# A change to a kernel

A Trainium2 kernel in Tile. Each change is traced through the code before it is run; then its result is given, and at the end why.

## The inputs

From the reference program:

~~~python
D_MODEL = 1024
BATCH = 1
SEQ = 256
DEPTH = 1
MEM_LEN = 256
MOBA_HEADS = 8
MOBA_HEAD_DIM = 64
MOBA_BLOCK = 256
MOBA_TOPK = 3
MOBA_Q_CHUNK = 32
RET_HEADS = 4
RET_QK_DIM = 128
RET_V_DIM = 128
RET_CHUNK = 128
ROPE_BASE = 10000.0
MEM_HEADS = 4
MEM_HEAD_DIM = 128
REL_BUCKETS = 32
REL_MAX_DIST = 2048
D_FF = 2816
CONV_WIDTH = 3
EPS = 1e-6
NEG_INF = -1e30
MOBA_W = MOBA_HEADS * MOBA_HEAD_DIM
RET_QK_W = RET_HEADS * RET_QK_DIM
RET_V_W = RET_HEADS * RET_V_DIM
MEM_W = MEM_HEADS * MEM_HEAD_DIM
IN_SIZES = (MOBA_W, MOBA_W, MOBA_W, RET_QK_W, RET_QK_W, RET_V_W, RET_V_W, MEM_W, D_MODEL, D_MODEL, D_MODEL)
IN_SPLIT_AT = tuple(int(s) for s in np.cumsum(IN_SIZES)[:-1])
D_IN = int(sum(IN_SIZES))
kernel_name = "hybrid_moba_retention_memory_block"
_drawn_inputs = setup_inputs
def setup_inputs(seed: int = 0) -> dict:
    key = jax.random.key(seed)
    ks = jax.random.split(key, 18)
    f32 = jnp.float32
    L = DEPTH
    def dense(k, shape, fan_in):
        return jax.random.normal(k, shape, f32) * fan_in ** -0.5
    def gain(k, shape):
        return 1.0 + 0.02 * jax.random.normal(k, shape, f32)
    return {
        "x": jax.random.normal(ks[0], (BATCH, SEQ, D_MODEL), f32),
        "mem": jax.random.normal(ks[1], (BATCH, MEM_LEN, D_MODEL), f32),
        "g_mix": gain(ks[2], (L, D_MODEL)),
        "w_in": dense(ks[3], (L, D_MODEL, D_IN), D_MODEL),
        "rel_bias": 0.5 * jax.random.normal(ks[4], (REL_BUCKETS, MOBA_HEADS), f32),
        "ret_gn_gain": gain(ks[5], (L, RET_V_W)),
        "g_mem": gain(ks[6], (L, D_MODEL)),
        "w_mem_kv": dense(ks[7], (L, D_MODEL, 2 * MEM_W), D_MODEL),
        "w_br_attn": dense(ks[8], (L, MOBA_W, D_MODEL), MOBA_W),
        "w_br_ret": dense(ks[9], (L, RET_V_W, D_MODEL), RET_V_W),
        "w_br_mem": dense(ks[10], (L, MEM_W, D_MODEL), MEM_W),
        "w_out": dense(ks[11], (L, D_MODEL, D_MODEL), D_MODEL),
        "g_ffn": gain(ks[12], (L, D_MODEL)),
        "w_up": dense(ks[13], (L, D_MODEL, 2 * D_FF), D_MODEL),
        "conv_w": dense(ks[14], (L, CONV_WIDTH, 2 * D_FF), CONV_WIDTH),
        "conv_b": 0.02 * jax.random.normal(ks[15], (L, 2 * D_FF), f32),
        "w_down": dense(ks[16], (L, D_FF, D_MODEL), D_FF),
        "g_final": gain(ks[17], (D_MODEL,)),
    }
def setup_inputs(seed=0):
    import zlib
    import numpy as np
    out = dict(_drawn_inputs(seed))
    spreads = {}
    factors = {'g_mix': 3.677,
     'ret_gn_gain': 7.899,
     'g_mem': 8.0,
     'g_ffn': 13.132,
     'conv_b': 12.597,
     'g_final': 8.229,
     'rel_bias': 2.822}
    for name, (base, spread) in spreads.items():
        noise = np.random.default_rng([zlib.crc32(name.encode()), seed]).standard_normal(out[name].shape)
        drawn = base * np.exp(spread * noise) if base else spread * noise
        out[name] = jnp.asarray(drawn.astype(out[name].dtype))
    for name, factor in factors.items():
        out[name] = (out[name] * factor).astype(out[name].dtype)
    return out
~~~

## The kernel

This version passes the check below.

~~~python
from collections import defaultdict
from contextlib import ExitStack
import numpy as np
import concourse.bass as bass
import concourse.tile as tile
from concourse import mybir
from concourse._compat import with_exitstack
FT = mybir.dt.float32
FR = mybir.dt.float32r
AF = mybir.ActivationFunctionType
OP = mybir.AluOpType
AX = mybir.AxisListType
P = 128
D = 1024
T = 256
KD = D // P
DFF = 2816
NF = DFF // P
EPS = 1e-6
NEG = -1e30
G_MEM, G_FFN, CONV_W, CONV_B = 0, 8, 16, 16 + 3 * 2 * NF
NPAR = CONV_B + 2 * NF
C_ID, C_COS, C_SIN, C_DEC, C_QIN, C_KOUT = 0, 128, 384, 640, 1152, 1664
NCONST = 1668
NREL = 384
NQ = 150
LA = 3
WARM = 16
PASSES = ((0, 0), (0, 1), (1, 0))
DEFER = 4
LAST = 3
@with_exitstack
def block_kernel(ctx, tc, w, xt, mt, xr, mr, par, cst, onehot, relb, gng, gfin, out):
    nc = tc.nc
    pool = lambda name, **k: ctx.enter_context(tc.tile_pool(name=name, bufs=1, **k))
    consts = pool("consts")
    rawp = pool("raw")
    wsp = pool("wsplit")
    act = pool("act")
    psp = pool("ps", space=bass.MemoryType.PSUM)
    dram = pool("dram", space=bass.MemoryType.DRAM)
    mixes = ExitStack()
    mix = mixes.enter_context(tc.tile_pool(name="mix", bufs=1))
    ctx.enter_context(tc.manual_schedule())
    def mm_ps():
        return psp.tile([P, 512], FT, name="mm", bufs=3)
    def s_ps():
        return psp.tile([P, 512], FT, name="sps", bufs=2)
    def t_ps():
        return psp.tile([P, 512], FT, name="tps", bufs=2)
    def y_ps():
        return psp.tile([P, 512], FT, name="yps", bufs=1)
    def raw8():
        return rawp.tile([P, 2048], FT, name="raw", bufs=4)
    def big8():
        return act.tile([P, 8 + 2048], FT, name="big8", bufs=2)
    def act16():
        return act.tile([P, 2, KD, T], FR, name="act16", bufs=2)
    def w2():
        return act.tile([P, 512], FT, name="w2", bufs=8)
    def qk_tile():
        return mix.tile([P, 4, T], FT, name="qk", bufs=2)
    def v_tile():
        return mix.tile([P, 2, 512], FT, name="vv", bufs=3)
    def yt_tile():
        return mix.tile([P, 2, 4, T], FR, name="yt", bufs=4)
    def kt(a):
        return a.rearrange("p (k t) -> p k t", t=T)
    def kt2(a):
        return a.rearrange("p (t d) -> p t d", d=D)
    def heads(a):
        return a.rearrange("p (h c) -> p h c", c=P)
    def bc2(a):
        return a[:, None, :].to_broadcast([P, 2, T])
    works = defaultdict(list)
    def at(p, fn, *args):
        works[p].append((fn, args))
    def tick():
        for fn, args in works.pop(count["used"] - 1, ()):
            fn(*args)
    raws, pieces = [], []
    count = {"used": 0}
    def load_ahead(n):
        while len(raws) < min(n, NQ // 2):
            raws.append(raw8())
            nc.sync.dma_start(raws[-1], w[len(raws) - 1])
    def piece_tiles():
        pieces.append((wsp.tile([P, 1024], FR, name="whi", bufs=4),
                       wsp.tile([P, 1024], FR, name="wlo", bufs=4)))
    def split_cols(q, a, b):
        hi, lo = pieces[q]
        r = raws[q // 2][:, 1024 * (q % 2) + a:1024 * (q % 2) + b]
        nc.scalar.copy(hi[:, a:b], r)
        nc.vector.tensor_tensor(out=lo[:, a:b], in0=r, in1=hi[:, a:b].bitcast(FT), op=OP.subtract)
    def piece():
        while len(pieces) < min(NQ, count["used"] + 1 + LA):
            q = len(pieces)
            load_ahead(q // 2 + 3)
            piece_tiles()
            split_cols(q, 0, 1024)
        count["used"] += 1
        return pieces[count["used"] - 1]
    def split_to(dst, s, src):
        nc.scalar.copy(dst[:, 0, s], src)
        nc.vector.tensor_tensor(out=dst[:, 1, s], in0=src, in1=dst[:, 0, s].bitcast(FT), op=OP.subtract)
    def proj_b(src, evac):
        ps = [mm_ps(), mm_ps()]
        for i in range(4):
            hi, lo = piece()
            for kk in range(2):
                k = 2 * i + kk
                wh, wl = hi[:, 512 * kk:512 * kk + 512], lo[:, 512 * kk:512 * kk + 512]
                for t in range(2):
                    xh, xl = src[:, 0, k, P * t:P * t + P], src[:, 1, k, P * t:P * t + P]
                    nc.tensor.matmul(ps[t], xh, wh, start=(k == 0), stop=False)
                    nc.tensor.matmul(ps[t], xl, wh, start=False, stop=False)
                    nc.tensor.matmul(ps[t], xh, wl, start=False, stop=(k == KD - 1))
            tick()
        for t in range(2):
            evac(t, ps[t])
    def unit(p, hi, lo, o, step, src, nk):
        order = [(k, a, b) for k in range(nk - 2) for a, b in PASSES]
        order += [(k, a, 0) for k in (nk - 2, nk - 1) for a in (0, 1)] + [(k, 0, 1) for k in (nk - 2, nk - 1)]
        for i, (k, a, b) in enumerate(order):
            wk = (hi, lo)[a][:, o + step * k:o + step * k + P]
            nc.tensor.matmul(p, wk, src[:, b, k], start=(i == 0), stop=(i == len(order) - 1))
    def proj_a(src, banks=1):
        ps = [mm_ps() for b in range(banks)]
        for f in range(2):
            hi, lo = piece()
            unit(ps[f % banks][:, T * f:T * f + T], hi, lo, 0, P, src, KD)
            tick()
        return kt(ps[0]) if banks == 1 else [kt(p)[:, f] for f, p in enumerate(ps)]
    def rsqrt(dst, ss, n, scale):
        v = act.tile([P, 2], FT, name="rs", bufs=3)
        nc.vector.tensor_scalar(v[:, :n], ss, scale, EPS, op0=OP.mult, op1=OP.add)
        nc.gpsimd.tensor_tensor(out=dst, in0=v[:, :n], in1=mhalf[:, :n], op=OP.pow)
    def gained(dst, k, src, g):
        nc.scalar.activation(dst[:, 0, k], src, AF.Copy, scale=g)
        nc.vector.scalar_tensor_tensor(dst[:, 1, k], src, g, dst[:, 0, k].bitcast(FT), op0=OP.mult, op1=OP.subtract)
    class Norm:
        def __init__(self, name, src, g, acc=None):
            self.src, self.g, self.acc = src, g, acc
            self.name = name
            self.col = consts.tile([P, 2], FT, name=name + "r")
            self.row = consts.tile([P, T], FT, name="nrow", bufs=2)
            self.out, self.tm = None, {}
        def squares(self, tok):
            self.ss = consts.tile([P, 2], FT, name=self.name + "s")
            for t in range(2):
                v = tok[:, D * t:D * t + D]
                nc.scalar.activation(v, v, AF.Square, accum_out=self.ss[:, t:t + 1])
        def factor_col(self):
            if self.acc is None:
                rsqrt(self.col, self.ss, 2, 1.0 / D)
                return
            ps = t_ps()
            for t in range(2):
                nc.tensor.matmul(ps[:, t:t + 1], self.acc[:, 0, P * t:P * t + P], one, start=True, stop=True)
            rsqrt(self.col, ps[:, 0:2], 2, 1.0 / D)
        def factor_row(self):
            ps = t_ps()
            for t in range(2):
                nc.tensor.transpose(ps[:, P * t:P * t + P], self.col[:, t:t + 1].to_broadcast([P, P]), ident)
            nc.vector.tensor_copy(self.row, ps[:, :T])
        def scaled(self, i):
            self.tm[i] = kt(w2())
            nc.gpsimd.tensor_tensor(out=self.tm[i], in0=self.src[:, 2 * i:2 * i + 2], in1=bc2(self.row), op=OP.mult)
        def split(self, i):
            if i == 0:
                self.out = act16()
            tm = self.tm.pop(i)
            for f in range(2):
                k = 2 * i + f
                gained(self.out, k, tm[:, f], self.g[:, k:k + 1])
        def set(self, col, row, scaled, split):
            at(col, self.factor_col)
            at(row, self.factor_row)
            for i in range(4):
                at(scaled, self.scaled, i)
                at(split + i, self.split, i)
    xs = big8()
    xf = kt(xs[:, 8:])
    for i in range(2):
        raws.append(raw8())
    w0, w1 = raws
    nc.scalar.dma_start(xs[:, :8 + T], xt[:, :8 + T])
    for a in (0, 512):
        nc.sync.dma_start(w0[:, a:a + 512], w[0, :, a:a + 512])
    nc.sync.dma_start(xs[:, 8 + T:8 + 2 * T], xt[:, 8 + T:8 + 2 * T])
    nc.sync.dma_start(w0[:, 1024:], w[0, :, 1024:])
    for i in range(2):
        a = 8 + 2 * T * (i + 1)
        nc.sync.dma_start(xs[:, a:a + 2 * T], xt[:, a:a + 2 * T])
        nc.sync.dma_start(w1[:, 1024 * i:1024 * i + 1024], w[1, :, 1024 * i:1024 * i + 1024])
    nc.sync.dma_start(xs[:, 8 + 6 * T:], xt[:, 8 + 6 * T:])
    load_ahead(3)
    ct = consts.tile([P, NCONST], FT, name="ct")
    ident = ct[:, C_ID:C_ID + P]
    nc.sync.dma_start(ct[:, :P], cst[:, :P])
    load_ahead(4)
    def token_rows(src):
        tok = raw8()
        nc.sync.dma_start(kt2(tok), src.rearrange("(t p) d -> p t d", p=P))
        return tok
    xtok = token_rows(xr)
    pr = consts.tile([P, NPAR], FT, name="pr")
    nc.sync.dma_start(pr, par)
    mhalf = consts.tile([P, 2], FT, name="mhalf")
    nc.vector.memset(mhalf, -0.5)
    one = consts.tile([P, 1], FT, name="one")
    nc.vector.memset(one, 1.0)
    zero = consts.tile([P, T], FR, name="zero")
    nc.vector.tensor_scalar(zero, mhalf[:, 0:1].to_broadcast([P, T]), 0.0, None, op0=OP.mult)
    nc.scalar.activation(act.tile([P, 2], FT, name="rs", bufs=3), mhalf, AF.Copy)
    wps = t_ps()
    for i in range(WARM):
        nc.tensor.matmul(wps[:, :T], zero[:, :P], zero, start=True, stop=True)
    xg = act16()
    nx = Norm("nx", xf, xs)
    def gain_x(k):
        gained(xg, k, xf[:, k], xs[:, k:k + 1])
    for k in range(LA):
        gain_x(k)
        piece_tiles()
        for a in (0, 512) if k == 0 else (0,):
            split_cols(k, a, a + (512 if k == 0 else 1024))
    def plain_v(dst):
        return lambda t, ps: nc.scalar.copy(dst[:, t], ps)
    vr, gr = v_tile(), v_tile()
    first = [(vr, 0, mm_ps()), (vr, 1, mm_ps()), (gr, 0, mm_ps()), (gr, 1, s_ps())]
    at(4, nx.squares, xtok)
    nx.set(6, 7, 7, 9)
    for k in range(KD):
        if k + LA < KD:
            gain_x(k + LA)
        hi, lo = piece()
        for g in (first[:2], first[2:]) if k < KD - 1 else [[b] for b in first]:
            for a, b in PASSES:
                for dst, t, ps in g:
                    o = 0 if dst is vr else 512
                    nc.tensor.matmul(ps, xg[:, b, k, P * t:P * t + P], (hi, lo)[a][:, o:o + 512],
                                     start=(k == 0 and a == b), stop=(k == KD - 1 and a == 1))
        tick()
    for dst, t, ps in first:
        nc.scalar.copy(dst[:, t], ps)
    ms = big8()
    mf = kt(ms[:, 8:])
    nm = Norm("nm", mf, pr[:, G_MEM:G_MEM + KD])
    def load_mem():
        nc.sync.dma_start(ms[:, 8:], mt)
        at(count["used"] + 2, nm.squares, token_rows(mr))
    at(9, load_mem)
    nm.set(15, 16, 16, 18)
    rb_sb = consts.tile([32, 8], FT, name="rb_sb")
    nc.sync.dma_start(rb_sb, relb)
    oh_sb = w2()[:32, :NREL]
    nc.sync.dma_start(oh_sb, onehot)
    hank = mix.tile([P, 8, 384], FT, name="hank", bufs=1)
    rel_d = dram.tile([8, NREL], FT, name="rel_d")
    tb = w2()[:8, :NREL]
    def rel_bias():
        ps = t_ps()
        nc.tensor.matmul(ps[:8, :NREL], rb_sb, oh_sb, start=True, stop=True)
        nc.vector.tensor_copy(tb, ps[:8, :NREL])
        nc.vector.memset(tb[:, :127], NEG)
    def rel_skew():
        base = rel_d[0:1, 0:1]
        for c0, n in ((0, 128), (128, 256)):
            nc.sync.dma_start(hank[:, :, c0:c0 + n],
                              bass.AP(tensor=base.tensor, offset=base.offset,
                                      ap=[[1, P], [NREL, 8], [1, n]]))
    at(9, rel_bias)
    at(11, nc.sync.dma_start, rel_d, tb)
    at(13, nc.sync.dma_start, ct[:, P:], cst[:, P:])
    at(12, rel_skew)
    qa, ka, va = qk_tile(), qk_tile(), v_tile()
    for dst in (qa, ka):
        for u in range(2):
            def late(d=dst[:, 2 * u:2 * u + 2], ps=proj_a(xg)):
                nc.vector.tensor_tensor(out=d, in0=ps, in1=bc2(nx.row), op=OP.mult)
            at(count["used"], late)
    xn = nx.out
    proj_b(xn, plain_v(va))
    ya = yt_tile()
    asc = 64 ** -0.5
    mo = {}
    halves = ((1, slice(0, 256)), (0, slice(256, 384)))
    def moba_s(i):
        mo["s"] = sps = [s_ps(), s_ps(), t_ps(), t_ps()]
        for f in range(2):
            for q, k, o in ((slice(128, 256), 256, 0), (slice(0, 128), 128, 256)):
                for hh in range(2):
                    pp = slice(64 * hh, 64 * hh + 64)
                    nc.tensor.matmul(sps[2 * f + hh][:, o:o + k], qa[pp, 2 * i + f, q], ka[pp, 2 * i + f, :k],
                                     start=True, stop=True)
    def moba_b(h):
        sp, sb = mo["s"][h % 4], w2()
        nc.vector.scalar_tensor_tensor(sb[:, :384], sp[:, :384], asc, hank[:, h, ::-1], op0=OP.mult, op1=OP.add)
        mx = act.tile([P, 2], FT, name="amx", bufs=4)
        for t, s in halves:
            nc.vector.tensor_reduce(out=mx[:, t:t + 1], in_=sb[:, s], axis=AX.X, op=OP.max, negate=True)
        mo["p", h] = sb, mx
    def moba_e(h):
        sb, mx = mo["p", h]
        sm = act.tile([P, 2], FT, name="asm", bufs=2)
        for t, s in halves:
            nc.scalar.activation(sb[:, s], sb[:, s], AF.Exp, bias=mx[:, t:t + 1], accum_out=sm[:, t:t + 1])
        mo["p", h] = sb, sm
    def moba_n(h):
        sb, sm = mo["p", h]
        ri = act.tile([P, 2], FT, name="ari", bufs=2)
        nc.vector.reciprocal(ri, sm)
        for t, s in halves:
            nc.vector.tensor_scalar(sb[:, s], sb[:, s], ri[:, t:t + 1], None, op0=OP.mult)
    def moba_t(h):
        sb, tp, pt = mo.pop(("p", h))[0], t_ps(), w2()
        nc.tensor.transpose(tp[:, 0:128], sb[:, 256:384], ident)
        nc.tensor.transpose(tp[:, 128:256], sb[:, 0:128], ident)
        nc.tensor.transpose(tp[:, 256:384], sb[:, 128:256], ident)
        nc.scalar.copy(pt[:, :384], tp[:, :384])
        mo["t", h] = pt
    def moba_v(i):
        mo["y"] = y_ps()
        for f in range(2):
            o = T * f
            for j, a in enumerate((0, 128)):
                for hh in range(2):
                    h = 4 * i + 2 * f + hh
                    src = mo["t", h][:, 0:256] if j == 0 else mo["t", h][:, 256:384]
                    nc.tensor.matmul(mo["y"][64 * hh:64 * hh + 64, o + a:o + 256], va[:, j, 64 * h:64 * h + 64],
                                     src, start=(j == 0), stop=(j == 1))
    def moba_y(i):
        split_to(ya, slice(2 * i, 2 * i + 2), kt(mo["y"]))
    for i in range(2):
        b = 20 + 8 * i
        at(b, moba_s, i)
        at(b + 8, moba_v, i)
        at(b + 9, moba_y, i)
        for j in range(4):
            at(b + 5 + j // 2 * 2, moba_t, 4 * i + j)
            at(b + 2 + j, moba_n, 4 * i + j)
            at(b + 1 + j, moba_e, 4 * i + j)
            at(b + j, moba_b, 4 * i + j)
    qm, km = yt_tile(), yt_tile()
    vm = act.tile([P, 8 + 2048], FR, name="big8", bufs=2)[:, 8:].rearrange("p (a m f) -> p a m f", a=2, m=2)
    for u in range(2):
        split_to(qm, slice(2 * u, 2 * u + 2), proj_a(xn))
    for u in range(2):
        split_to(km, slice(2 * u, 2 * u + 2), proj_a(nm.out))
    proj_b(nm.out, lambda t, ps: split_to(vm, t, ps))
    ym = yt_tile()
    msc = 128 ** -0.5
    me = {}
    def mem_s(h):
        sp, pm = s_ps(), kt(w2())
        for t in range(2):
            for i, (a, b) in enumerate(PASSES):
                nc.tensor.matmul(sp[:, T * t:T * t + T], qm[:, a, h, P * t:P * t + P], km[:, b, h],
                                 start=(i == 0), stop=(i == 2))
        mx, neg = [act.tile([P, 2], FT, name=n, bufs=2) for n in ("mmx", "mnm")]
        nc.vector.tensor_reduce(out=mx[:, :, None], in_=kt(sp), axis=AX.X, op=OP.max)
        nc.vector.tensor_scalar(neg, mx, -msc, None, op0=OP.mult)
        me["p", h] = pm, sp, neg
    def mem_e(h):
        pm, sp, neg = me["p", h]
        sm = act.tile([P, 2], FT, name="msm", bufs=2)
        for t in range(2):
            nc.scalar.activation(pm[:, t], sp[:, T * t:T * t + T], AF.Exp, bias=neg[:, t:t + 1],
                                 scale=msc, accum_out=sm[:, t:t + 1])
        me["p", h] = pm, sm
    def mem_n(h):
        pm, sm = me["p", h]
        ri = act.tile([P, 2], FT, name="mri", bufs=2)
        nc.vector.reciprocal(ri, sm)
        for t in range(2):
            nc.vector.tensor_scalar(pm[:, t], pm[:, t], ri[:, t:t + 1], None, op0=OP.mult)
    def mem_t(h):
        pm, tp = me.pop(("p", h))[0], t_ps()
        pt = act.tile([P, 2, 512], FR, name="pt", bufs=1)
        for m in range(2):
            for t in range(2):
                nc.tensor.transpose(tp[:, T * m + P * t:T * m + P * t + P], pm[:, t, P * m:P * m + P], ident)
        split_to(pt, slice(0, 512), tp)
        me["t", h] = pt
    def mem_v(h):
        if h % 2 == 0:
            me["y"] = y_ps()
        o = T * (h % 2)
        for m in range(2):
            for i, (a, b) in enumerate(PASSES):
                nc.tensor.matmul(me["y"][:, o:o + T], vm[:, a, m, P * h:P * h + P], me["t", h][:, b, T * m:T * m + T],
                                 start=(m == 0 and i == 0), stop=(m == 1 and i == 2))
    def mem_y(i):
        split_to(ym, slice(2 * i, 2 * i + 2), kt(me["y"]))
    for h in range(4):
        b = 34 + 3 * h
        at(b + 4, mem_v, h)
        if h % 2 == 1:
            at(b + 5, mem_y, h // 2)
        at(b + 3, mem_t, h)
        at(b + 2, mem_n, h)
        at(b + 1, mem_e, h)
        at(b, mem_s, h)
    cos, sin = ct[:, C_COS:C_COS + T], ct[:, C_SIN:C_SIN + T]
    gnb = mix.tile([P, 8, 384], FT, name="hank", bufs=1).rearrange("p h c -> p (h c)")[:, :512]
    at(34, nc.sync.dma_start, gnb, bass.AP(tensor=gng.tensor, offset=gng.offset, ap=[[0, P], [1, 512]]))
    qr, kr = qk_tile(), qk_tile()
    for dst in (qr, kr):
        for u in range(2):
            ps = proj_a(xn)
            d, tmp = dst[:, 2 * u:2 * u + 2], kt(w2())
            nc.vector.tensor_tensor(out=d, in0=ps, in1=bc2(cos), op=OP.mult)
            for a, b in ((0, 64), (64, 0)):
                nc.vector.tensor_tensor(out=tmp[a:a + 64], in0=ps[b:b + 64],
                                        in1=sin[b:b + 64, None, :].to_broadcast([64, 2, T]), op=OP.mult)
            nc.gpsimd.tensor_tensor(out=d, in0=d, in1=tmp, op=OP.add)
    yr = yt_tile()
    dec = ct[:, C_DEC:C_DEC + 512]
    qin = ct[:, C_QIN:C_QIN + 512]
    re = {}
    def ret_k():
        re["k"] = act.tile([P, 4], FT, name="rk", bufs=1)
        nc.vector.tensor_scalar(re["k"], ct[:, C_KOUT:C_KOUT + 4], nx.col[:, 0:1], None, op0=OP.mult)
    def ret_x():
        sp, sd = s_ps(), w2()
        for h in range(4):
            nc.tensor.matmul(sp[:, P * h:P * h + P], kr[:, h, 0:P], qr[:, h, P:T], start=True, stop=True)
        for h in range(4):
            o = slice(P * h, P * h + P)
            nc.vector.scalar_tensor_tensor(sd[:, o], sp[:, o], re["k"][:, h:h + 1], qin[:, o], op0=OP.mult, op1=OP.mult)
        re["x"] = heads(sd)
    def ret_gate(t):
        re["g", t] = w2()
        nc.scalar.activation(re["g", t], gr[:, t], AF.Sigmoid, scale=nx.col[:, t:t + 1])
    def ret_gain(t):
        nc.vector.scalar_tensor_tensor(gr[:, t], gr[:, t], nx.col[:, t:t + 1], re.pop(("g", t)), op0=OP.mult, op1=OP.mult)
        nc.gpsimd.tensor_tensor(out=gr[:, t], in0=gr[:, t], in1=gnb, op=OP.mult)
    def ret_s(n):
        sp, c = s_ps(), slice(P * n, P * n + P)
        for h in range(4):
            nc.tensor.matmul(sp[:, P * h:P * h + P], kr[:, h, c], qr[:, h, c], start=True, stop=True)
        sd = w2()
        nc.vector.scalar_tensor_tensor(sd, sp, nx.col[:, n:n + 1], dec, op0=OP.mult, op1=OP.mult)
        re["sd", n] = heads(sd)
    def ret_y(n):
        yp, sd = y_ps(), re.pop(("sd", n))
        for h in range(4):
            o = slice(P * h, P * h + P)
            nc.tensor.matmul(yp[:, o], sd[:, h], vr[:, n, o], start=True, stop=(n == 0))
            if n == 1:
                nc.tensor.matmul(yp[:, o], re["x"][:, h], vr[:, 0, o], start=False, stop=True)
        bs = act.tile([P, 4, 6], FT, name="bs", bufs=1)
        mv = act.tile([P, 4, 2], FT, name="mv", bufs=1)
        rg = act.tile([P, 4], FT, name="rg", bufs=1)
        for h in range(4):
            nc.vector.bn_stats(bs[:, h], yp[:, P * h:P * h + P])
            nc.vector.bn_aggr(mv[:, h], bs[:, h])
        for i in range(2):
            rsqrt(rg[:, 2 * i:2 * i + 2], mv[:, 2 * i:2 * i + 2, 1], 2, 1.0)
        re["y", n] = yp, mv, rg
    def ret_n(n):
        yp, mv, rg = re.pop(("y", n))
        yn = heads(w2())
        for h in range(4):
            nc.vector.tensor_scalar(yn[:, h], yp[:, P * h:P * h + P], mv[:, h, 0:1], rg[:, h:h + 1],
                                    op0=OP.subtract, op1=OP.mult)
        nc.vector.tensor_mul(yn, yn, heads(gr[:, n]))
        re["n", n] = yn
    def ret_t(n):
        yn = re.pop(("n", n))
        if n == 0:
            re["t"] = [t_ps(), t_ps()]
        for h in range(4):
            o = T * (h % 2) + P * n
            nc.tensor.transpose(re["t"][h // 2][:, o:o + P], yn[:, h], ident)
    def ret_split(i):
        split_to(yr, slice(2 * i, 2 * i + 2), kt(re["t"][i]))
    for p, fn, *args in ((41, ret_k), (43, ret_gate, 0), (44, ret_gain, 0), (45, ret_s, 0), (45, ret_s, 1),
                         (46, ret_gate, 1), (46, ret_y, 0), (46, ret_x), (47, ret_gain, 1), (48, ret_n, 0),
                         (51, ret_t, 0), (51, ret_y, 1), (53, ret_n, 1), (55, ret_t, 1),
                         (56, ret_split, 0), (57, ret_split, 1)):
        at(p + 3, fn, *args)
    x2 = {}
    def load_x():
        x2["x"] = kt(raw8())
        nc.sync.dma_start(x2["x"], xt[:, 8:].rearrange("p (k t) -> p k t", t=T))
    at(70, load_x)
    mrg = kt(big8()[:, 8:])
    for bi, y in enumerate((ya, ym, yr)):
        for fp in range(4):
            z = proj_a(xn)
            hi, lo = piece()
            sg = kt(w2())
            nc.scalar.activation(sg, z, AF.Sigmoid)
            last = (bi, fp) == (2, 3)
            bps = [mm_ps() for f in range(1 + last)]
            for f in range(2):
                unit(bps[f * last][:, T * f:T * f + T], hi, lo, P * f, T, y, 4)
            bp = kt(bps[0])
            tick()
            m = mrg[:, 2 * fp:2 * fp + 2]
            if bi == 0:
                nc.vector.tensor_tensor(out=m, in0=bp, in1=sg, op=OP.mult)
            elif bi == 1:
                tm = kt(w2())
                nc.vector.tensor_tensor(out=tm, in0=bp, in1=sg, op=OP.mult)
                nc.gpsimd.tensor_tensor(out=m, in0=m, in1=tm, op=OP.add)
            else:
                if fp == 0:
                    mh = act16()
                tms = [w2()[:, :T] for f in range(2)]
                for f in range(2):
                    nc.vector.tensor_tensor(out=tms[f], in0=kt(bps[f * last])[:, f], in1=sg[:, f], op=OP.mult)
                    nc.vector.tensor_tensor(out=tms[f], in0=m[:, f], in1=tms[f], op=OP.add)
                for f in range(2):
                    split_to(mh, 2 * fp + f, tms[f])
    hg = act16()
    hT = kt(big8()[:, 8:])
    mixes.close()
    ffn = pool("ffn")
    nh = Norm("nh", hT, pr[:, G_FFN:G_FFN + KD], kt(w2()))
    for u in range(4):
        ps = proj_a(mh, 2)
        s = slice(2 * u, 2 * u + 2)
        for k in (2 * u, 2 * u + 1):
            nc.vector.tensor_tensor(out=hT[:, k], in0=ps[k % 2], in1=x2["x"][:, k], op=OP.add)
        for k in (2 * u, 2 * u + 1):
            gained(hg, k, hT[:, k], nh.g[:, k:k + 1])
        sq = nh.acc if u == 0 else kt(w2())
        nc.scalar.activation(sq, hT[:, s], AF.Square)
        if u:
            nc.vector.tensor_tensor(out=nh.acc, in0=nh.acc, in1=sq, op=OP.add)
        if u == 3:
            nc.vector.tensor_tensor(out=nh.acc[:, 0], in0=nh.acc[:, 0], in1=nh.acc[:, 1], op=OP.add)
    hN = ffn.tile([P, 2, D], FT, name="hN")
    groups = {}
    def residual():
        groups[0] = [(0, 512, t_ps()), (512, 1024, t_ps())]
        groups[1] = [(0, 512, s_ps()), (512, 768, y_ps()), (768, 1024, s_ps())]
        for t in range(2):
            for a, b, ps in groups[t]:
                for c in range(a, b, P):
                    nc.tensor.matmul(ps[:, c - a:c - a + P], hT[:, c // P, P * t:P * t + P], ident,
                                     is_transpose=True, start=(c == a), stop=False)
    U0 = 84
    nh.set(U0 + 1, U0 + 2, U0 + 2, U0 + 3)
    at(U0 + 43, residual)
    gfb = ffn.tile([P, D], FT, name="gfb")
    nc.sync.dma_start(gfb, bass.AP(tensor=gfin.tensor, offset=gfin.offset, ap=[[0, P], [1, D]]))
    ah = ffn.tile([P, 2, NF, T], FR, name="ah")
    acs = {}
    def cw(i, f):
        return pr[:, CONV_W + i * 2 * NF + f:CONV_W + i * 2 * NF + f + 1]
    def conv(f, ps):
        acs[f] = ac = kt(w2())
        for i in range(2):
            c = f + NF * i
            nc.scalar.activation(ac[:, i], ps[:, i], AF.Identity, bias=pr[:, CONV_B + c:CONV_B + c + 1],
                                 scale=cw(2, c))
        for s in (1, 2):
            for i in range(2):
                c = f + NF * i
                nc.vector.scalar_tensor_tensor(ac[:, i, s:], ps[:, i, :T - s], cw(2 - s, c), ac[:, i, s:],
                                               op0=OP.mult, op1=OP.add)
    def gate(f):
        ac = acs[f]
        nc.scalar.activation(ac[:, 0], ac[:, 0], AF.Gelu)
        nc.vector.tensor_mul(ac[:, 0], ac[:, 0], ac[:, 1])
    def keep(f):
        split_to(ah, f, acs.pop(f)[:, 0])
    for f in range(NF):
        ps = proj_a(hg if f < DEFER else nh.out)
        p = count["used"]
        if f < DEFER:
            def late(ps=ps, f=f, us=kt(w2())):
                nc.vector.tensor_tensor(out=us, in0=ps, in1=bc2(nh.row), op=OP.mult)
                at(U0 + 7 + 10 * f, conv, f, us)
            at(p, late)
            p = U0 + 7 + 10 * f
        else:
            conv(f, ps)
        at(p + 1, gate, f)
        at(p + 2, keep, f)
    def down(f, hi, lo, t, a, b, ps):
        xh, xl = ah[:, 0, f, P * t:P * t + P], ah[:, 1, f, P * t:P * t + P]
        p = ps[:, :b - a]
        nc.tensor.matmul(p, xh, hi[:, a:b], start=False, stop=False)
        nc.tensor.matmul(p, xl, hi[:, a:b], start=False, stop=False)
        nc.tensor.matmul(p, xh, lo[:, a:b], start=False, stop=(f == NF - 1))
    for f in range(NF - LAST):
        hi, lo = piece()
        for t in range(2):
            for g in groups[t]:
                down(f, hi, lo, t, *g)
        tick()
    nc.scalar.activation(act.tile([P, 2], FT, name="rs", bufs=3), mhalf, AF.Sqrt, scale=-1.0)
    ws = [piece() for _ in range(LAST)]
    assert not works, (list(works), count)
    outv = out.rearrange("(t p) d -> p t d", p=P)
    sums = [], []
    def finish_sum(t, i):
        for j in range(LAST):
            down(NF - LAST + j, *ws[j], t, *groups[t][i])
    def square(t, i):
        a, b, ps = groups[t][i]
        ss = act.tile([P, 1], FT, name="oss", bufs=4)
        nc.scalar.activation(w2()[:, :b - a], ps[:, :b - a], AF.Square, accum_out=ss)
        v = act.tile([P, 1], FT, name="osv", bufs=4)
        if b < D:
            nc.vector.tensor_scalar(v, ss, 1.0 / D, sums[t][i - 1] if i else EPS, op0=OP.mult, op1=OP.add)
        else:
            nc.scalar.activation(v, ss, AF.Sqrt, bias=sums[t][i - 1], scale=1.0 / D)
        sums[t].append(v)
    def gain(t, i):
        a, b, ps = groups[t][i]
        nc.vector.tensor_tensor(out=hN[:, t, a:b], in0=ps[:, :b - a], in1=gfb[:, a:b], op=OP.mult)
    def finish(t):
        ro = act.tile([P, 1], FT, name="ro", bufs=2)
        nc.vector.reciprocal(ro, sums[t][-1])
        a, b, ps = groups[t][-1]
        nc.vector.scalar_tensor_tensor(hN[:, t, a:b], ps[:, :b - a], ro, gfb[:, a:b], op0=OP.mult, op1=OP.mult)
        nc.sync.dma_start(outv[:, t, a:b], hN[:, t, a:b])
        nc.scalar.activation(hN[:, t, :512], hN[:, t, :512], AF.Copy, scale=ro)
        nc.scalar.dma_start(outv[:, t, :512], hN[:, t, :512])
        if a > 512:
            nc.vector.tensor_scalar(hN[:, t, 512:a], hN[:, t, 512:a], ro, None, op0=OP.mult)
            nc.sync.dma_start(outv[:, t, 512:a], hN[:, t, 512:a])
    for t in range(2):
        for i in range(len(groups[t])):
            finish_sum(t, i)
            if (t, i) == (1, 0):
                finish(0)
            square(t, i)
            if groups[t][i][1] < D:
                gain(t, i)
    finish(1)
def _constants():
    f = np.float32
    c = np.zeros((P, NCONST), f)
    c[:, C_ID:C_ID + P] = np.eye(P, dtype=f)
    half = 64
    inv = np.power(f(10000.0), -np.arange(half, dtype=f) / f(half)).astype(f)
    ang = (np.arange(T, dtype=f)[:, None] * inv).astype(f)
    cos, sin = np.cos(ang).astype(f).T, np.sin(ang).astype(f).T
    c[:half, C_COS:C_COS + T] = cos
    c[half:, C_COS:C_COS + T] = cos
    c[:half, C_SIN:C_SIN + T] = sin
    c[half:, C_SIN:C_SIN + T] = -sin
    lg = np.log1p(-np.power(2.0, -5.0 - np.arange(4)))
    i = np.arange(P)
    d = i[None, :] - i[:, None]
    ks = 128 ** -0.5
    for h in range(4):
        c[:, C_DEC + P * h:C_DEC + P * h + P] = np.where(d >= 0, np.exp(lg[h] * np.maximum(d, 0)), 0.0) * ks
        c[:, C_QIN + P * h:C_QIN + P * h + P] = np.exp(lg[h] * (i + 1.0))[None, :]
        c[:, C_KOUT + h] = np.exp(lg[h] * (P - 1.0 - i)) * ks
    dist = np.arange(NREL) - 127
    df = np.maximum(dist, 1).astype(f)
    large = 16 + (np.log(df / f(16)) / f(np.log(2048 / 16)) * f(16)).astype(np.int32)
    b = np.where(dist < 16, np.maximum(dist, 0), np.minimum(large, 31))
    onehot = (np.arange(32)[:, None] == b[None, :]).astype(f)
    return c, onehot
def _weights(i):
    q = []
    def cols(w, c0, n, step=128):
        for c in range(c0, c0 + n, step):
            b = w[:, c:c + step]
            q.append(b.reshape(-1, P, step).transpose(1, 0, 2).reshape(P, 1024))
    def rows(w, c0):
        for r in range(0, D, 256):
            q.append(w[r:r + 256, c0:c0 + 512].reshape(2, P, 512).transpose(1, 0, 2).reshape(P, 1024))
    wi, kv = i["w_in"][0], i["w_mem_kv"][0]
    for r in range(0, D, P):
        q.append(wi[r:r + P, 2560:3584])
    cols(wi, 0, 512)
    cols(wi, 512, 512)
    rows(wi, 1024)
    cols(wi, 3584, 512)
    cols(kv, 0, 512)
    rows(kv, 512)
    cols(wi, 1536, 512)
    cols(wi, 2048, 512)
    for z, name in ((4096, "w_br_attn"), (6144, "w_br_mem"), (5120, "w_br_ret")):
        for fp in range(4):
            cols(wi, z + 256 * fp, 256)
            cols(i[name][0], 256 * fp, 256, 256)
    cols(i["w_out"][0], 0, D)
    up = i["w_up"][0]
    for f in range(NF):
        cols(up, P * f, P)
        cols(up, DFF + P * f, P)
    dn = i["w_down"][0]
    for f in range(NF):
        q.append(dn[P * f:P * f + P])
    a = np.empty((len(q) // 2, P, 2048), np.float32)
    for j, b in enumerate(q):
        a[j // 2, :, 1024 * (j % 2):1024 * (j % 2) + 1024] = b
    return a
def _perpart(v):
    return np.asarray(v).reshape(-1, P).T
def kernel(**inputs):
    import concourse.bacc as _bacc
    from concourse.bass_utils import run_bass_kernel_spmd as _run
    i = {k: np.asarray(v) for k, v in inputs.items()}
    cst, onehot = _constants()
    cw = i["conv_w"][0]
    par = np.concatenate([_perpart(i["g_mem"][0]), _perpart(i["g_ffn"][0]),
                          _perpart(cw[0]), _perpart(cw[1]), _perpart(cw[2]), _perpart(i["conv_b"][0])], axis=1)
    tr = lambda a: np.ascontiguousarray(a.T.reshape(KD, P, T).transpose(1, 0, 2))
    arrays = {
        "w": _weights(i),
        "xt": np.concatenate([_perpart(i["g_mix"][0]), tr(i["x"][0]).reshape(P, KD * T)], axis=1),
        "mt": tr(i["mem"][0]).reshape(P, KD * T),
        "xr": i["x"][0], "mr": i["mem"][0],
        "par": par, "cst": cst, "onehot": onehot, "relb": i["rel_bias"],
        "gng": i["ret_gn_gain"][0], "gfin": i["g_final"],
    }
    arrays = {k: np.ascontiguousarray(v) for k, v in arrays.items()}
    nc = _bacc.Bacc("TRN2", target_bir_lowering=False, num_devices=1)
    args = {k: nc.dram_tensor(f"in_{k}", a.shape, mybir.dt.from_np(a.dtype), kind="ExternalInput").ap()
            for k, a in arrays.items()}
    args["out"] = nc.dram_tensor("out_dram", (T, D), FT, kind="ExternalOutput").ap()
    with tile.TileContext(nc) as tc:
        block_kernel(tc, **args)
    r = _run(nc, [{f"in_{k}": a for k, a in arrays.items()}], core_ids=[0])
    return r.results[0]["out_dram"].reshape(1, T, D)
~~~

## The check

Each version is built for the chip and then run in the instruction-level simulator with its race detector on. The run must end, and the outputs must be finite and agree with the reference within bounds. A version can fail by a data race, a semaphore race, a deadlock, NaN or inf, wrong values, a read of memory that it has not written, or a refusal by the build. The simulator fills memory that was never written with NaN and refuses most reads of bytes that still belong to an earlier tile. Tile gives a tile its slot at its first write; tiles of one tag take their slots in the order in which the code first writes them, while other ready work may be reordered; a deadlock over slots is found when the kernel is built.

## Change 1, to the kernel above

~~~diff
--- before.py
+++ after.py
@@ -30,7 +30,7 @@
 DEFER = 4
 LAST = 3
 @with_exitstack
-def block_kernel(ctx, tc, w, xt, mt, xr, mr, par, cst, onehot, relb, gng, gfin, out):
+def block_kernel(ctx, tc, w, xt, mt, xr, mr, par, cst, relb, gng, gfin, out):
     nc = tc.nc
     pool = lambda name, **k: ctx.enter_context(tc.tile_pool(name=name, bufs=1, **k))
     consts = pool("consts")
@@ -252,18 +252,16 @@
         at(count["used"] + 2, nm.squares, token_rows(mr))
     at(9, load_mem)
     nm.set(15, 16, 16, 18)
-    rb_sb = consts.tile([32, 8], FT, name="rb_sb")
+    rb_sb = consts.tile([8, 32], FT, name="rb_sb")
     nc.sync.dma_start(rb_sb, relb)
-    oh_sb = w2()[:32, :NREL]
-    nc.sync.dma_start(oh_sb, onehot)
     hank = mix.tile([P, 8, 384], FT, name="hank", bufs=1)
     rel_d = dram.tile([8, NREL], FT, name="rel_d")
     tb = w2()[:8, :NREL]
     def rel_bias():
-        ps = t_ps()
-        nc.tensor.matmul(ps[:8, :NREL], rb_sb, oh_sb, start=True, stop=True)
-        nc.vector.tensor_copy(tb, ps[:8, :NREL])
-        nc.vector.memset(tb[:, :127], NEG)
+        nc.gpsimd.memset(tb[:, :127], NEG)
+        for b, a, n in _bucket_runs():
+            src = rb_sb[:, b:b + n] if n == 16 and b == 0 else rb_sb[:, b:b + 1].to_broadcast([8, n])
+            nc.gpsimd.tensor_copy(tb[:, 127 + a:127 + a + n], src)
     def rel_skew():
         base = rel_d[0:1, 0:1]
         for c0, n in ((0, 128), (128, 256)):
@@ -655,12 +653,13 @@
         c[:, C_DEC + P * h:C_DEC + P * h + P] = np.where(d >= 0, np.exp(lg[h] * np.maximum(d, 0)), 0.0) * ks
         c[:, C_QIN + P * h:C_QIN + P * h + P] = np.exp(lg[h] * (i + 1.0))[None, :]
         c[:, C_KOUT + h] = np.exp(lg[h] * (P - 1.0 - i)) * ks
-    dist = np.arange(NREL) - 127
-    df = np.maximum(dist, 1).astype(f)
-    large = 16 + (np.log(df / f(16)) / f(np.log(2048 / 16)) * f(16)).astype(np.int32)
-    b = np.where(dist < 16, np.maximum(dist, 0), np.minimum(large, 31))
-    onehot = (np.arange(32)[:, None] == b[None, :]).astype(f)
-    return c, onehot
+    return c
+def _bucket_runs():
+    f = np.float32
+    d = np.arange(16, NREL - P + 1)
+    b = 16 + (np.log(d.astype(f) / f(16)) / f(np.log(2048 / 16)) * f(16)).astype(np.int32)
+    b = np.minimum(b, 31)
+    return [(0, 0, 16)] + [(int(k), int(d[b == k][0]), int((b == k).sum())) for k in np.unique(b)]
 def _weights(i):
     q = []
     def cols(w, c0, n, step=128):
@@ -703,7 +702,7 @@
     import concourse.bacc as _bacc
     from concourse.bass_utils import run_bass_kernel_spmd as _run
     i = {k: np.asarray(v) for k, v in inputs.items()}
-    cst, onehot = _constants()
+    cst = _constants()
     cw = i["conv_w"][0]
     par = np.concatenate([_perpart(i["g_mem"][0]), _perpart(i["g_ffn"][0]),
                           _perpart(cw[0]), _perpart(cw[1]), _perpart(cw[2]), _perpart(i["conv_b"][0])], axis=1)
@@ -713,7 +712,7 @@
         "xt": np.concatenate([_perpart(i["g_mix"][0]), tr(i["x"][0]).reshape(P, KD * T)], axis=1),
         "mt": tr(i["mem"][0]).reshape(P, KD * T),
         "xr": i["x"][0], "mr": i["mem"][0],
-        "par": par, "cst": cst, "onehot": onehot, "relb": i["rel_bias"],
+        "par": par, "cst": cst, "relb": i["rel_bias"].T,
         "gng": i["ret_gn_gain"][0], "gfin": i["g_final"],
     }
     arrays = {k: np.ascontiguousarray(v) for k, v in arrays.items()}
~~~

### Trace

1. The diff, hunk by hunk.
- The signature loses `onehot`.
- `rb_sb` goes from `[32, 8]` to `[8, 32]` in `consts`, still filled by `nc.sync.dma_start(rb_sb, relb)`.
- `oh_sb`, one `w2` tile, and its DMA are removed.
- `rel_bias` loses a `t_ps()` tile, one matmul, and a VectorE copy and memset. It gains a GpSimd memset of `tb[:, :127]` and a loop of GpSimd `tensor_copy` from `rb_sb`.
- `_constants` returns only `c`. `_bucket_runs` is new.
- On the host, `cst = _constants()`, `onehot` leaves `arrays`, and `relb` becomes `i["rel_bias"].T`.

2. Names and shapes. `arrays` now has w, xt, mt, xr, mr, par, cst, relb, gng, gfin. With `out` added, these are exactly the parameters after `tc`. `rel_bias` is (REL_BUCKETS, MOBA_HEADS) = (32, 8), so its transpose is (8, 32). `np.ascontiguousarray` runs on every array before shapes are taken, so DRAM rows hold one head's 32 buckets. The DMA is 8 by 32 on both sides. `_bucket_runs` uses only `np`, `NREL` and `P`, all module names.

3. Does the loop write every column of `tb`? The memset covers 0..126. The first triple is (0, 0, 16): columns 127..142, from `rb_sb[:, 0:16]`, which has 16 columns. Then `d = arange(16, 384 - 128 + 1)` is 16..256, 241 values. The factor is 16/ln 128 = 3.2976. Bucket 16 holds d below 16·e^0.303 = 21.7, so d = 16..21: triple (16, 16, 6), columns 143..148. In the middle, bucket 20 spans 16·e^1.213 = 53.8 to 16·e^1.516 = 72.9, so d = 54..72: triple (20, 54, 19), columns 181..199. At the end, 3.2976·ln 16 = 9.14, so the last bucket is 25, from 16·e^2.729 = 245.2: d = 246..256, n = 11, columns 373..383. Since b is nondecreasing in d, each bucket is one contiguous run and the runs meet. Columns 0..383 are all written, with no index past 383.

4. Are the values the old ones? Old column c had `dist = c - 127`; column 127 is distance 0. Distances 0..15 took their own bucket, and larger ones the same float32 expression with the same cap at 31. Below column 127 the result was overwritten with NEG. The new code places bucket b of head h on partition h at the same columns. The one-hot matmul is replaced by a copy of fp32, so only its rounding could vanish. The special case `n == 16 and b == 0` fires for the first triple alone, since every other b is at least 16.

5. Are the new operands legal? `tb` and `rb_sb` are SBUF tiles starting at partition 0 with 8 partitions. The Trainium skill's GPSIMD page lists `memset` and `tensor_copy` among that engine's operations, and bars it only from PSUM, which the new lines do not touch. The broadcast source is `[8, 1]` expanded along the free dimension, partition still dim 0. Both dtypes are fp32, and NEG = -1e30 is representable.

6. Ordering around `tb` and `rb_sb`. Could a copy run before `relb` lands, or the store before the last copy? `rb_sb` is a pool tile written by the DMA and read by the copy; `tb` is a pool tile read by `at(11, nc.sync.dma_start, rel_d, tb)`. Both are tracked accesses, so Tile generates the waits. The GpSimd instructions write disjoint columns and none reads what another wrote, so the skill's warning about consecutive Pool instructions on different cores does not reach them. `rel_skew` at 12 reads `rel_d` by lines the diff leaves alone.

7. Slots and cycles. The first loop consumes eight pieces, so ticks 0..7 precede these lines; the four `nx.scaled` tiles at 7 are earlier `w2` writes. Removing `oh_sb` takes one tile from the sequence, and `tb` is first written at tick 9, before `nm.scaled` at 16. Removing one `tps` tile, itself freed by a copy at once, leaves the remaining sequence with the same neighbours or one fewer. Can GpSimd wait on something behind itself? Its copy needs the `relb` DMA, which is put on the sync queue before tick 9 runs `load_mem`. That DMA needs no GpSimd result of tick 9, so no circle closes.

8. Space: `rb_sb` grows from 32 to 128 bytes per partition.
- Main tiles: raw 32768, wsplit 32768, big8 2·8224 = 16448, act16 32768, w2 16384, pt 4096.
- Consts: ct 6672 padded to 6688, pr 768, nrow 2048, zero 1024.
- Mix: 8192 + 12288 + 32768 + 12288 = 65536.
- These total 211296.

Small act tiles at 32-byte padding: rs 96, amx 128, asm/ari/mmx/mnm/msm/mri 384, rk 32, bs 96, mv 32, rg 32, oss 128, osv 128, ro 64, total 1120. Small consts: five Norm columns and sums beyond the rows 160, mhalf 32, one 32, rb_sb now 128, total 352. The sum is 212768 against about 208 KiB, leaving a thin margin. The later `ffn` pool, 8192 + 4096 + 45056 = 57344, replaces the larger mix. PSUM stays at 3 + 2 + 2 + 1 = 8 banks.

9. Removed waits. The old matmul's wait on `oh_sb` and the VectorE evacuation go with their data; no other line used `oh_sb`, and `tb` has no reader other than the store. The GpSimd neighbours are `nx.scaled` at 7 and `nm.scaled` at 16, on other tiles.

10. Weighing. No fault was followed to a failure. The riskiest new access is the broadcast read of `rb_sb[:, b:b + 1]` by GpSimd into `tb`, closed by the tracked `nc.sync.dma_start(rb_sb, relb)` and by runs that tile 127..383 exactly. The thin space margin is the remaining doubt, since the skill gives the usable size only as about 208 KiB. The forecast is a pass.

Verdict before the run: it passes the check (chance of passing: 90 in 100).

### Result

The version passed the check. It also gave the right result on a Trainium2 chip.

## Why change 1 passed

A near version read memory that it had not written, or went out of bounds:

~~~text
RuntimeError: Attempt to read data for sbuf tensor w2_329 (id: 60) accessed memory that's partially uninitialized
~~~

From that version to this one:

~~~diff
--- before.py
+++ after.py
@@ -657,5 +657,5 @@
 def _bucket_runs():
     f = np.float32
-    d = np.arange(16, T)
+    d = np.arange(16, NREL - P + 1)
     b = 16 + (np.log(d.astype(f) / f(16)) / f(np.log(2048 / 16)) * f(16)).astype(np.int32)
     b = np.minimum(b, 31)
~~~

The delicate place is whether the runs fill all of `tb`. Before, `nc.vector.tensor_copy(tb, ps[:8, :NREL])` wrote all 384 columns in one instruction. Now the memset writes 0..126 and each run writes `127 + a` up to `127 + a + n - 1`. With `d = np.arange(16, NREL - P + 1)` the distances end at 256. The last triple is then (25, 246, 11), columns 373..383, so nothing is left for `at(11, nc.sync.dma_start, rel_d, tb)`, which reads the whole slice.

In the near version `d = np.arange(16, T)` ends at 255, so the last run is 10 long and stops at column 382. Column 383 keeps whatever the slot held, on 8 partitions. The message names a `w2` tile that is "partially uninitialized". `tb` is a `w2` tile and the store to `rel_d` is likely the read meant; the message does not name the instruction.

`rel_skew` reads at most column 127 + 255 = 382, so the missing column could not have changed a result; the full-width store alone meets it. The deciding rule here, that every byte the store reads must have been written, is the check's and the message's; the column count is the code's. The near version on a chip is not run.

The trace in hindsight. The forecast was right. Step 3 decided it: memset 0..126, first run 127..142, last run 373..383, 241 distances, all of which recount correctly. Step 9 is false in "The GpSimd neighbours are `nx.scaled` at 7 and `nm.scaled` at 16": `nm.set(15, 16, 16, 18)` puts `factor_col` at 15, and its `rsqrt` issues a GpSimd `pow` there, the next GpSimd work after tick 9. It touches other tiles, so nothing follows from it. The 212768 bytes of step 8 recount, and the result settles that doubt: the build found room. The pass in the simulator and the correct chip run also settle the GpSimd broadcast copy named as the riskiest access.

To carry over. When one full-width write is replaced by computed runs, take the last run's start and length and check that its final column reaches the end of the slice the next reader takes whole, even where later readers never use that column.
